# A change to a kernel

A Trainium2 kernel in Tile. Each change is traced through the code before it is run; then its result is given, and at the end why.

## The inputs

From the reference program:

~~~python
D_MODEL = 1024
BATCH = 1
SEQ = 1024
DEPTH = 1
N_HEADS = 8
HEAD_DIM = 64
ATTN_WIDTH = N_HEADS * HEAD_DIM
IDX_HEADS = 8
IDX_DIM = 64
TOPK_MAX = 256
Q_BLOCK = 64
POOL_WIDTH = D_MODEL - ATTN_WIDTH
POOL_WINDOWS = (2, 4, 8, 16)
N_POOL_GROUPS = len(POOL_WINDOWS)
POOL_GROUP_DIM = POOL_WIDTH // N_POOL_GROUPS
D_FF = -(-8 * D_MODEL // (3 * 256)) * 256
ROPE_THETA = 10000.0
LN_EPS = 1e-5
ALPHA = (2.0 * DEPTH) ** 0.25
BETA = (8.0 * DEPTH) ** -0.25
N_MOD = 6
IN_SPLITS = (ATTN_WIDTH, ATTN_WIDTH, ATTN_WIDTH, POOL_WIDTH,
             IDX_HEADS * IDX_DIM, IDX_DIM, IDX_HEADS)
W_IN_COLS = sum(IN_SPLITS)
kernel_name = "hymba_dsa_pool_deepnorm_adaln"
_drawn_inputs = setup_inputs
def setup_inputs(seed: int = 0) -> dict:
    key = jax.random.key(seed)
    ks = jax.random.split(key, 16)
    f32 = jnp.float32
    x = jax.random.normal(ks[0], (BATCH, SEQ, D_MODEL), f32)
    c = jax.random.normal(ks[1], (BATCH, D_MODEL), f32)
    w_mod = jax.random.normal(ks[2], (DEPTH, D_MODEL, N_MOD * D_MODEL), f32) * (0.5 * D_MODEL ** -0.5)
    b_mod = 0.02 * jax.random.normal(ks[3], (DEPTH, N_MOD * D_MODEL), f32)
    col_scale = np.concatenate([
        np.full(ATTN_WIDTH, 1.0), np.full(ATTN_WIDTH, 1.0),
        np.full(ATTN_WIDTH, BETA), np.full(POOL_WIDTH, BETA),
        np.full(IDX_HEADS * IDX_DIM, 1.0), np.full(IDX_DIM, 1.0), np.full(IDX_HEADS, 1.0)
    ]).astype(np.float32) * (D_MODEL ** -0.5)
    w_in = jax.random.normal(ks[4], (DEPTH, D_MODEL, W_IN_COLS), f32) * jnp.asarray(col_scale)
    w_pool = jax.random.normal(ks[5], (DEPTH, N_POOL_GROUPS, POOL_GROUP_DIM, POOL_GROUP_DIM), f32) * (POOL_GROUP_DIM ** -0.5)
    pool_scale = 1.0 + 0.1 * jax.random.normal(ks[6], (DEPTH, POOL_WIDTH), f32)
    w_o = jax.random.normal(ks[7], (DEPTH, D_MODEL, D_MODEL), f32) * (BETA * D_MODEL ** -0.5)
    ln1_g = 1.0 + 0.02 * jax.random.normal(ks[8], (DEPTH, D_MODEL), f32)
    ln1_b = 0.02 * jax.random.normal(ks[9], (DEPTH, D_MODEL), f32)
    w_gate = jax.random.normal(ks[10], (DEPTH, D_MODEL, D_FF), f32) * (D_MODEL ** -0.5)
    w_up = jax.random.normal(ks[11], (DEPTH, D_MODEL, D_FF), f32) * (BETA * D_MODEL ** -0.5)
    w_down = jax.random.normal(ks[12], (DEPTH, D_FF, D_MODEL), f32) * (BETA * D_FF ** -0.5)
    ln2_g = 1.0 + 0.02 * jax.random.normal(ks[13], (DEPTH, D_MODEL), f32)
    ln2_b = 0.02 * jax.random.normal(ks[14], (DEPTH, D_MODEL), f32)
    return {"x": x, "c": c, "w_mod": w_mod, "b_mod": b_mod, "w_in": w_in,
            "w_pool": w_pool, "pool_scale": pool_scale, "w_o": w_o,
            "ln1_g": ln1_g, "ln1_b": ln1_b, "w_gate": w_gate, "w_up": w_up,
            "w_down": w_down, "ln2_g": ln2_g, "ln2_b": ln2_b}
def setup_inputs(seed=0):
    import zlib
    import numpy as np
    out = dict(_drawn_inputs(seed))
    spreads = {}
    factors = {'b_mod': 8.0,
     'pool_scale': 8.0,
     'ln1_g': 8.841,
     'ln1_b': 8.357,
     'ln2_g': 7.54,
     'ln2_b': 7.87}
    for name, (base, spread) in spreads.items():
        noise = np.random.default_rng([zlib.crc32(name.encode()), seed]).standard_normal(out[name].shape)
        drawn = base * np.exp(spread * noise) if base else spread * noise
        out[name] = __import__('jax').numpy.asarray(drawn.astype(out[name].dtype))
    for name, factor in factors.items():
        out[name] = (out[name] * factor).astype(out[name].dtype)
    return out
~~~

## The kernel

This version passes the check below.

~~~python
import math
from contextlib import ExitStack
import numpy as np
import concourse.bass as bass
import concourse.tile as tile
from concourse import mybir
from concourse.masks import make_identity
from concourse._compat import with_exitstack
F32 = mybir.dt.float32
F32R = mybir.dt.float32r
I32 = mybir.dt.int32
I16 = mybir.dt.int16
U16 = mybir.dt.uint16
BF16 = mybir.dt.bfloat16
AF = mybir.ActivationFunctionType
ALU = mybir.AluOpType
P = 128
S = 1024
D = 1024
NT = S // P
KT = D // P
NH = 8
HD = 64
TOPK = 256
FF = 2816
NFT = FF // P
ALPHA = 2.0 ** 0.25
LN_EPS = 1e-5
WINDOWS = (2, 4, 8, 16)
BIG = 1.0e30
NEG = -3.0e38
NOT_TAKEN = -(2.0 ** 100)
STEP_A = 4.4
STEP_D = 2.6
GROUP_US = 6.0
UNIT_US = 4.0
def f_(ap):
    return ap.bitcast(F32)
@with_exitstack
def decoder_layer_kernel(
    ctx: ExitStack,
    tc: tile.TileContext,
    x_in, xT_in, c_in, cs_in, cnt_in, crow_in, wma_in, wmc_in, wmg_in, bcol_in, bg_in,
    wiq_in, wikw_in, wu_in, wq_in, wk_in, wv_in, wpool_in, pscale_in, wo_in,
    lncol_in, ln_in, wg_in, wup_in, wd_in, out, dbg=None,
):
    nc = tc.nc
    V, A, G, T, SP = nc.vector, nc.scalar, nc.gpsimd, nc.tensor, nc.sync
    area, at = {}, (nc.sbuf_base + 31) // 32 * 32
    for nm_, words in (("H", 16384), ("W", 8192), ("K", 8192), ("V", 8192), ("X", 8640), ("R", 3072),
                       ("G", 1024), ("T", 2048), ("C", 1280)):
        area[nm_] = at
        at += 4 * words
    nc.alloc_sbuf_tensor("arena", [P, (at - nc.sbuf_base) // 4], F32)
    ps2 = ctx.enter_context(tc.tile_pool(name="ps2", bufs=2, space=bass.MemoryType.PSUM))
    ps1 = ctx.enter_context(tc.tile_pool(name="ps1", bufs=4, space=bass.MemoryType.PSUM))
    def buf(where, off, n, name, dt=F32):
        return nc.alloc_sbuf_tensor_at(f"{name}_{where}{off}", [P, n], dt, offset=area[where] + 4 * off).ap()
    n_ps = [0]
    def psA(nm="pa"):
        n_ps[0] += 1
        return ps1.tile([P, 512], F32, tag="ps1", name=f"{nm}_{n_ps[0]}")
    def psB(nm="pb"):
        n_ps[0] += 1
        return ps2.tile([P, 1024], F32, tag="ps2", name=f"{nm}_{n_ps[0]}")
    def dump(name, ap, r=False):
        if dbg is not None and name in dbg:
            SP.dma_start(dbg[name], ap)
    hT = [buf("H", k * 2048, 2048, "hT", F32R) for k in range(KT)]
    WS = [buf("W", k * 2048, 2048, "ws", F32R) for k in range(4)]
    RAW = [buf("R", i * 1024, 1024, "raw") for i in range(3)]
    GR = buf("G", 0, 1024, "gr")
    XS = buf("X", 0, 4224, "score")
    C = buf("C", 0, 768, "const")
    att, atm = buf("C", 768, 256, "att"), buf("C", 1024, 256, "atm")
    co = [0]
    def const(n):
        a = C[:, co[0] : co[0] + n]
        co[0] += n
        assert co[0] <= 768
        return a
    ccol = const(8)
    silc = const(8)
    bcol = const(32)
    SP.dma_start(ccol, c_in)
    ident = const(128)
    make_identity(nc, ident)
    ones = const(128)
    G.memset(ones, 1.0)
    cmask = const(256)
    G.memset(cmask, 0.0)
    G.affine_select(cmask[:, 128:256], cmask[:, 128:256], pattern=[[-1, P]], compare_op=ALU.is_ge,
                    fill=-BIG, base=0, channel_multiplier=1)
    lnc = const(16)
    m1 = const(16)
    m2 = const(16)
    h2c = const(16)
    wq8 = const(64)
    pscale = const(4)
    cnt = const(64)
    n_raw = [0]
    def raw_slot():
        n_raw[0] += 1
        return RAW[(n_raw[0] - 1) % 3]
    def split(dst, raw, n, lo_eng=None):
        A.activation(dst[:, 0:n], raw, AF.Copy)
        (lo_eng or V).tensor_tensor(dst[:, n : 2 * n], raw, f_(dst[:, 0:n]), ALU.subtract)
    def load_w(dst, src, lo_eng=None):
        raw = raw_slot()
        SP.dma_start(raw, src)
        split(dst, raw, 1024, lo_eng)
    def hh(k, lo, t0, n):
        b = 1024 if lo else 0
        return hT[k][:, b + t0 : b + t0 + n]
    def ww(k, lo, c0, n):
        b = (1024 if lo else 0) + (k % 2) * 512
        return WS[k // 2][:, b + c0 : b + c0 + n]
    SPLITS = ((0, 0), (0, 1), (1, 0))
    def mm_k(ps, lhs, rhs, ks):
        for k in ks:
            for m, (a, b) in enumerate(SPLITS):
                T.matmul(ps, lhs(k, a), rhs(k, b), start=(k == 0 and m == 0), stop=(k == KT - 1 and m == 2))
    ikst = buf("V", 4608, 1024, "ikst")
    wik = buf("K", 0, 1152, "wik", F32R)
    wmr = [buf("K", 2048 + i * 2048, 2048, "wm") for i in range(3)]
    xtr = [buf("V", i * 1024, 1024, "xt") for i in range(7)]
    wik_raw = buf("X", 5248, 576, "wikraw")
    srow = buf("X", 4224, 1024, "srow")
    SP.dma_start(srow, crow_in.to_broadcast([P, 1024]))
    A.activation(srow, srow, AF.Silu)
    psq = {}
    pb0, pb1 = psB("iq"), psB("iq")
    psq[2], psq[3] = pb0[:, 0:512], pb0[:, 512:1024]
    psq[4], psq[5] = pb1[:, 0:512], pb1[:, 512:1024]
    psq[6] = psA("iq")
    psk = [psA("ik"), psA("ik")]
    def wikk(k, lo):
        b = (576 if lo else 0) + k * 72
        return wik[:, b : b + 72]
    def dot(wm, col):
        V.tensor_tensor_reduce(wm, wm, srow, 1.0, 0.0, ALU.mult, ALU.add, col)
    for j in range(KT):
        wm = wmr[j % 3]
        for hf in range(2):
            SP.dma_start(wm[:, hf * 1024 : (hf + 1) * 1024], wma_in[j][:, hf * 1024 : (hf + 1) * 1024])
        xt = xtr[j % 7]
        SP.dma_start(xt, xT_in[j])
        if j == 0:
            SP.dma_start(bcol, bcol_in)
        if j % 2 == 0:
            raw_iq = raw_slot()
            SP.dma_start(raw_iq, wiq_in[j // 2])
        if j == 0:
            SP.dma_start(wik_raw, wikw_in)
        mj = m1[:, 2 * j : 2 * j + 2]
        for hf in range(2):
            dot(wm[:, hf * 1024 : (hf + 1) * 1024], mj[:, hf : hf + 1])
        V.tensor_tensor(mj, mj, bcol[:, 2 * j : 2 * j + 2], ALU.add)
        V.tensor_scalar(mj[:, 0:1], mj[:, 0:1], 1.0, None, ALU.add)
        A.activation(hT[j][:, 0:1024], xt, AF.Identity, bias=mj[:, 1:2], scale=mj[:, 0:1])
        V.tensor_scalar(xt, xt, mj[:, 0:1], mj[:, 1:2], ALU.mult, ALU.add)
        V.tensor_tensor(hT[j][:, 1024:2048], xt, f_(hT[j][:, 0:1024]), ALU.subtract)
        if j % 2 == 0:
            split(WS[j // 2], raw_iq, 1024, G)
        if j == 0:
            split(wik, wik_raw, 576)
        for t in range(2, 7):
            mm_k(psq[t], lambda k, a: hh(k, a, t * P, P), lambda k, b: ww(k, b, 0, 512), [j])
        for c in range(2):
            mm_k(psk[c][0:72, :], lambda k, b: wikk(k, b), lambda k, a: hh(k, a, c * 512, 512), [j])
    dump("m1", m1)
    cs = GR
    SP.dma_start(cs, cs_in)
    csv = cs.rearrange("p (t two d) -> p t two d", two=2, d=64)
    V.tensor_scalar(silc, ccol, -1.0, None, ALU.mult)
    A.activation(silc, silc, AF.Exp)
    V.tensor_scalar(silc, silc, 1.0, None, ALU.add)
    V.reciprocal(silc, silc)
    V.tensor_tensor(silc, silc, ccol, ALU.mult)
    def rope(eng, dst, tmp, src, cosv, sinv):
        sv = src.rearrange("p n (two d) -> p n two d", two=2)
        tv = tmp.rearrange("p n (two d) -> p n two d", two=2)
        s4 = sinv.rearrange("p n (two d) -> p n two d", two=2)
        eng.tensor_tensor(tv, sv[:, :, ::-1, :], s4, ALU.mult)
        eng.tensor_tensor(dst, src, cosv, ALU.mult)
        eng.tensor_tensor(dst, dst, tmp, ALU.add)
    def bc(ap, n):
        return ap.unsqueeze(1).to_broadcast([P, n, 64])
    v3 = lambda ap: ap.rearrange("p (n d) -> p n d", d=64)
    def rope_tok(eng, raw, tmp, t):
        rope(eng, v3(raw), v3(tmp), v3(raw), bc(csv[:, t, 0, :], 8), bc(csv[:, t, 1, :], 8))
    iqraw = buf("V", 0, 3072, "iqraw")
    iqtmp = buf("V", 3072, 512, "iqtmp")
    ql2 = buf("V", 3584, 1024, "ql", F32R)
    rbr = buf("V", 5632, 1536, "rope")
    q_d = tc.dram_tile([NT, P, 512], F32, name="q_d")
    pool_d = tc.dram_tile([4, P, S], F32, name="pool_d")
    ptmp = buf("C", 768, 512, "ptmp")
    n_rb = [0]
    def rope_pool(t, pp):
        raw = rbr[:, (n_rb[0] % 3) * 512 : (n_rb[0] % 3) * 512 + 512]
        n_rb[0] += 1
        A.activation(raw, pp, AF.Copy)
        rope_tok(G, raw, ptmp, t)
        return raw
    def proj_pieces(t, w0=0):
        pp = psA("pj")
        def piece(k0):
            return lambda: mm_k(pp, lambda k, a: hh(k, a, t * P, P), lambda k, b: ww(k, b, 0, 512), [k0, k0 + 1])
        return pp, [piece(k0) for k0 in range(0, KT, 2)]
    q_spill = []
    raws = {}
    def q_evac(t, pp):
        q_spill.append((t, rope_pool(t, pp)))
    def q_flush(keep):
        while len(q_spill) > keep:
            t, raw = q_spill.pop(0)
            SP.dma_start(q_d[t], raw)
    def iq_take(i):
        A.activation(iqraw[:, (i - 2) * 512 : (i - 1) * 512], psq[i], AF.Copy)
    def iq_raw(i):
        return iqraw[:, (i - 2) * 512 : (i - 1) * 512]
    pp7, pcs7 = proj_pieces(7)
    psq[7] = pp7
    macc = buf("X", 5504, 1024, "modacc")
    MRING = [buf("T", 0, 1024, "modraw"), buf("T", 1024, 1024, "modraw"), buf("X", 6528, 1024, "modraw"),
             buf("V", 7168, 1024, "modraw")]
    n_m = [0]
    def mring():
        n_m[0] += 1
        return MRING[n_m[0] % 4]
    def gate_acc(row, acc, ring, ahead):
        slots = []
        def load(k):
            if k < KT:
                wm = ring()
                SP.dma_start(wm, wmg_in[row, k])
                slots.append(wm)
        for k in range(ahead):
            load(k)
        for k in range(KT):
            load(k + ahead)
            if k == 0:
                V.tensor_scalar(acc, slots[k], silc[:, 0:1], None, ALU.mult)
            else:
                V.scalar_tensor_tensor(acc, slots[k], silc[:, k : k + 1], acc, ALU.mult, ALU.add)
            yield
    def mods():
        SP.dma_start(lnc, lncol_in)
        slots = []
        def load(u):
            if u < 16:
                wm = mring()
                SP.dma_start(wm, wmc_in[u // 8, u % 8])
                slots.append(wm)
        for u in range(3):
            load(u)
        for u in range(16):
            load(u + 3)
            dot(slots[u], m2[:, u : u + 1])
            yield
        V.tensor_tensor(m2, m2, bcol[:, 16:32], ALU.add)
        V.scalar_tensor_tensor(h2c[:, 0:8], m2[:, 8:16], 1.0, lnc[:, 0:8], ALU.add, ALU.mult)
        V.scalar_tensor_tensor(h2c[:, 8:16], m2[:, 8:16], 1.0, lnc[:, 8:16], ALU.add, ALU.mult)
        V.tensor_tensor(h2c[:, 8:16], h2c[:, 8:16], m2[:, 0:8], ALU.add)
        yield from gate_acc(0, macc, mring, 3)
    mod_steps = mods()
    for kp in range(3):
        raws[kp] = raw_slot()
        SP.dma_start(raws[kp], wq_in[kp])
    for _ in range(4):
        next(mod_steps)
    pcs7[0]()
    pcs7[1]()
    for c in range(2):
        A.activation(ikst[0:72, c * 512 : (c + 1) * 512], psk[c][0:72, :], AF.Copy)
    pk = [psA("ikt"), psA("ikt")]
    for t in range(NT):
        T.transpose(pk[t // 4][:, (t % 4) * 128 : (t % 4) * 128 + 72], ikst[0:72, t * P : (t + 1) * P], ident[0:72, 0:72])
    pcs7[2]()
    pcs7[3]()
    iq_take(2)
    ikr = buf("X", 5248, 512, "ikr")
    ikt = buf("X", 5760, 512, "ikt")
    for c in range(2):
        pv = pk[c].rearrange("p (t d) -> p t d", d=128)
        rope(V, v3(ikr)[:, c * 4 : c * 4 + 4], v3(ikt)[:, c * 4 : c * 4 + 4], pv[:, :, 0:64],
             csv[:, c * 4 : c * 4 + 4, 0, :], csv[:, c * 4 : c * 4 + 4, 1, :])
        V.tensor_scalar(wq8.rearrange("p (t h) -> p t h", h=8)[:, c * 4 : c * 4 + 4, :], pv[:, :, 64:72],
                        float(np.float32(8.0 ** -0.5)), None, ALU.mult)
    rope_tok(V, iq_raw(2), iqtmp, 2)
    for _ in range(8):
        next(mod_steps)
    for kp in range(3):
        split(WS[kp], raws[kp], 1024, V if kp == 1 else G)
    raws[3] = raw_slot()
    SP.dma_start(raws[3], wq_in[3])
    for i in range(3, 7):
        iq_take(i)
    split(WS[3], raws[3], 1024)
    iq_take(7)
    for i in range(3, NT):
        rope_tok(G, iq_raw(i), ptmp, i)
    qpend = []
    pp, pcs = proj_pieces(0)
    pcs[0]()
    pcs[1]()
    ikE = buf("K", 2048, 1024, "ikE", F32R)
    ikO = buf("K", 3072, 1024, "ikO", F32R)
    qa2 = buf("K", 0, 2048, "qa", F32R)
    rrr = buf("K", 4096, 4096, "relu")
    def q_transpose(src):
        pt = psA("qT")
        for pr in range(4):
            T.transpose(pt[:, pr * P : (pr + 1) * P], src[:, pr * P : (pr + 1) * P], ident)
        return pt
    def q_operands(pt, qa, ql):
        pv = pt.rearrange("p (r t) -> p r t", t=P)
        qv = qa.rearrange("p (r e t) -> p r e t", e=2, t=P)
        A.activation(qv[0:64, :, 0, :], pv[0:64], AF.Copy)
        A.activation(qv[64:128, :, 1, :], pv[64:128], AF.Copy)
        A.activation(qv[64:128, :, 0, :], pv[0:64], AF.Copy)
        A.activation(qv[0:64, :, 1, :], pv[64:128], AF.Copy)
        lv = ql.rearrange("p (r t) -> p r t", t=P)
        V.tensor_tensor(lv[0:64], pv[0:64], f_(qv[0:64, :, 0, :]), ALU.subtract)
        V.tensor_tensor(lv[64:128], pv[64:128], f_(qv[64:128, :, 1, :]), ALU.subtract)
    def chunks(n):
        return [(c, min(512, n - c)) for c in range(0, n, 512)]
    def scores_pair(ps_e, ps_o, qa, ql, pr, kE, kO, n):
        for ps_, e, ks in ((ps_e, 0, kE), (ps_o, 1, kO)):
            for c0, w in chunks(n):
                T.matmul(ps_[:, c0 : c0 + w], qa[:, (2 * pr + e) * P : (2 * pr + e + 1) * P], ks[:, c0 : c0 + w],
                         start=True, stop=False)
        for c0, w in chunks(n):
            for ps_, e, ks in ((ps_e, 0, kE), (ps_o, 1, kO)):
                rows = slice(64 * e, 64 * e + 64)
                T.matmul(ps_[:, c0 : c0 + w], ql[rows, pr * P : (pr + 1) * P], ks[rows, c0 : c0 + w],
                         start=False, stop=True)
    pt2 = q_transpose(iq_raw(2))
    for c in range(2):
        pt = psA("ikT")
        for t in range(4):
            T.transpose(pt[0:64, t * P : (t + 1) * P], ikr[:, (c * 4 + t) * 64 : (c * 4 + t + 1) * 64], ident)
        cc = slice(c * 512, (c + 1) * 512)
        A.activation(ikE[0:64, cc], pt[0:64, :], AF.Copy)
        A.activation(ikO[64:128, cc], pt[0:64, :], AF.Copy)
        V.tensor_tensor(ikE[64:128, cc], pt[0:64, :], f_(ikE[0:64, cc]), ALU.subtract)
        V.tensor_tensor(ikO[0:64, cc], pt[0:64, :], f_(ikE[0:64, cc]), ALU.subtract)
    dump("ikr", ikr)
    dump("wq8", wq8)
    def iq_ops(i):
        return qa2[:, (i % 2) * 1024 : (i % 2) * 1024 + 1024], ql2[:, (i % 2) * 512 : (i % 2) * 512 + 512]
    q_operands(pt2, *iq_ops(2))
    pcs[2]()
    pcs[3]()
    qpend.append((0, pp))
    s_off, o = {}, 0
    for i in range(2, NT):
        s_off[i] = o
        o += P * (i + 1)
    assert o == 4224
    def score(i):
        return XS[:, s_off[i] : s_off[i] + P * (i + 1)]
    n_rr = [0]
    qt = [1, None, []]
    def q_piece():
        if not qt[2]:
            if qt[0] >= NT:
                return
            qt[1], qt[2] = proj_pieces(qt[0])
        qt[2].pop(0)()
        if not qt[2]:
            qpend.append((qt[0], qt[1]))
            qt[0] += 1
    for i in range(2, NT):
        n = P * (i + 1)
        qa, ql = iq_ops(i)
        sc = score(i)
        for pr in range(4):
            pe, po = psB("lg"), psB("lg")
            scores_pair(pe, po, qa, ql, pr, ikE, ikO, n)
            q_piece()
            if pr == 1 and i + 1 < NT:
                nxt = q_transpose(iq_raw(i + 1))
            for e, pp in ((0, pe), (1, po)):
                h = 2 * pr + e
                rr = rrr[:, (n_rr[0] % 4) * 1024 : (n_rr[0] % 4) * 1024 + n]
                n_rr[0] += 1
                A.activation(rr, pp[:, 0:n], AF.Relu, scale=0.125)
                w1 = wq8[:, i * 8 + h : i * 8 + h + 1]
                if h == 0:
                    V.tensor_scalar(sc, rr, w1, 0.0, ALU.mult, ALU.add)
                else:
                    V.scalar_tensor_tensor(sc, rr, w1, sc, ALU.mult, ALU.add)
            next(mod_steps, None)
            if pr == 1 and i + 1 < NT:
                q_operands(nxt, *iq_ops(i + 1))
            if pr == 2 and qpend:
                q_flush(1)
                q_evac(*qpend.pop(0))
        dg = sc[:, n - P : n]
        G.affine_select(dg, dg, pattern=[[-1, P]], compare_op=ALU.is_ge, fill=NEG, base=0, channel_multiplier=1)
        dump(f"score{i}", sc)
    keysA = {2: (0, 192), 3: (192, 256), 4: (448, 320), 5: (768, 384)}
    kA = buf("X", 4224, 1152, "keysA")
    kD = buf("T", 0, 960, "keysD")
    junkD = buf("T", 960, 512, "junkD").bitcast(BF16)
    junkA = buf("T", 1472, 384, "junkA").bitcast(BF16)
    colsA = buf("X", 5376, 128, "colsA")
    colsD = buf("X", 8576, 64, "colsD")
    keys = {i: kA[:, o : o + w].bitcast(I16) for i, (o, w) in keysA.items()}
    keys[6], keys[7] = kD[:, 0:448].bitcast(I16), kD[:, 448:960].bitcast(I16)
    biased = set()
    def bisect(tiles, cols, on_act, step):
        nt = len(tiles)
        col = lambda q: cols[:, q * 4 : q * 4 + nt]
        cntc, kp, sg, cand, pr, M, ng, th, ib, thr = (col(q) for q in range(10))
        kv = {i: keys[i] for i in tiles}
        one = lambda c, m: c[:, m : m + 1]
        for m, i in enumerate(tiles):
            V.tensor_scalar(junkD[:, 0 : P * (i + 1)], score(i), 0.0, 0.0, ALU.is_ge, ALU.add, accum_out=one(cntc, m))
            yield 1.2 * i / 7
        V.tensor_scalar(pr, cntc, float(TOPK), None, ALU.is_ge)
        V.tensor_scalar(sg, pr, 2.0, -1.0, ALU.mult, ALU.add)
        for m, i in enumerate(tiles):
            n = P * (i + 1)
            V.tensor_scalar(one(kp, m), one(pr, m), -float(2 * TOPK - 1 - n), -float(n - TOPK + 1), ALU.mult, ALU.add)
        for m, i in enumerate(tiles):
            sc = score(i)
            V.tensor_scalar(sc, sc, one(sg, m), None, ALU.mult)
            hv = sc.bitcast(I16).rearrange("p (n two) -> p n two", two=2)
            V.tensor_copy(kv[i], hv[:, :, 1])
            if on_act:
                V.tensor_scalar(one(thr, m), one(kp, m), -2.0, -float(P * (i + 1)), ALU.mult, ALU.add)
            yield 1.2 * i / 7
        def search_v(bits, base, low):
            V.memset(cand, float(1 << (bits - 1)))
            for b in range(bits - 1, -1, -1):
                for m, i in enumerate(tiles):
                    dt = U16 if low else I16
                    V.tensor_scalar(junkD[:, 0 : P * (i + 1)].bitcast(dt), kv[i].bitcast(dt), one(cand, m), one(base, m),
                                    ALU.is_ge, ALU.add, accum_out=one(cntc, m))
                yield 0.0
                V.tensor_scalar(pr, cntc, 0.0, float(1 << b), ALU.is_ge, ALU.mult)
                off = -float(1 << (b - 1)) if b > 0 else -1.0
                V.scalar_tensor_tensor(cand, pr, off, cand, ALU.add, ALU.add)
                yield step
        def search_a(bits, low):
            V.memset(cand, 0.5 - float(1 << (bits - 1)))
            for b in range(bits - 1, -1, -1):
                for m, i in enumerate(tiles):
                    A.activation(junkA[:, 0 : P * (i + 1)], kv[i].bitcast(U16 if low else I16), AF.Sign, bias=one(cand, m),
                                 accum_out=one(cntc, m))
                yield 0.6 * step
                V.tensor_tensor(pr, cntc, thr, ALU.is_ge)
                V.tensor_scalar(pr, pr, -float(1 << b), float(1 << (b - 1)) if b > 0 else 1.0, ALU.mult, ALU.add)
                V.tensor_tensor(cand, cand, pr, ALU.add)
                yield 0.4 * step
            V.tensor_scalar(cand, cand, -1.0, 0.5, ALU.mult, ALU.add)
        yield from (search_a(15, False) if on_act else search_v(15, kp, False))
        V.tensor_copy(M, cand)
        for m, i in enumerate(tiles):
            V.tensor_scalar(junkD[:, 0 : P * (i + 1)].bitcast(I16), kv[i], one(M, m), one(kp, m), ALU.is_gt, ALU.add,
                            accum_out=one(ng, m))
            lv = score(i).bitcast(U16).rearrange("p (n two) -> p n two", two=2)
            V.scalar_tensor_tensor(kv[i].bitcast(U16), kv[i], one(M, m), lv[:, :, 0], ALU.is_equal, ALU.mult)
            if on_act:
                V.tensor_scalar(one(thr, m), one(ng, m), -2.0, -float(P * (i + 1)), ALU.mult, ALU.add)
            yield 1.8 * i / 7
        yield from (search_a(16, True) if on_act else search_v(16, ng, True))
        V.tensor_copy(ib.bitcast(I32), M)
        V.tensor_scalar(ib.bitcast(I32), ib.bitcast(I32), 16, None, ALU.logical_shift_left)
        V.tensor_copy(th.bitcast(I32), cand)
        V.tensor_tensor(th.bitcast(I32), th.bitcast(I32), ib.bitcast(I32), ALU.bitwise_or)
        V.tensor_tensor(M, th, sg, ALU.mult)
        for m, i in enumerate(tiles):
            n = P * (i + 1)
            sc = score(i)
            T1 = one(M, m)
            eq, lt = kv[i].bitcast(BF16), junkD[:, 0:n]
            V.tensor_scalar(sc, sc, one(sg, m), None, ALU.mult)
            V.tensor_scalar(eq, sc, T1, None, ALU.is_equal)
            V.tensor_scalar(lt, sc, T1, float(TOPK - n), ALU.is_lt, ALU.add, accum_out=one(ng, m))
            V.tensor_scalar(sc, lt, NOT_TAKEN, None, ALU.mult)
            V.tensor_scalar(one(ng, m), one(ng, m), -0.5, None, ALU.add)
            yield 3.0 * i / 7
            V.tensor_tensor_scan(lt[:, ::-1], eq[:, ::-1], eq[:, ::-1], one(ng, m), ALU.add, ALU.bypass)
            V.scalar_tensor_tensor(eq, lt, 0.0, eq, ALU.is_lt, ALU.mult)
            yield 2.5 * i / 7
            V.scalar_tensor_tensor(sc, eq, NOT_TAKEN, sc, ALU.mult, ALU.add)
            dump(f"bias{i}", sc)
            biased.add(i)
            yield 1.2 * i / 7
    streams = [[1.0, bisect([4, 5], colsA[:, 0:64], True, STEP_A)], [2.0, bisect([2, 3], colsA[:, 64:128], True, STEP_A)],
               [0.0, bisect([7, 6], colsD, False, STEP_D)]]
    clock = [0.0]
    def advance():
        st = min(streams, key=lambda a: a[0])
        try:
            st[0] += next(st[1])
        except StopIteration:
            streams.remove(st)
    def need(i):
        while i not in biased:
            advance()
    def bg(us):
        clock[0] += us
        while streams and min(a[0] for a in streams) < clock[0]:
            advance()
    SP.dma_start(pscale, pscale_in)
    SP.dma_start(cnt, cnt_in)
    wps = buf("X", 7552, 1024, "wps", F32R)
    PADW = 1040
    ub = [buf("V", i * PADW, PADW, "ub") for i in range(3)]
    phi, plo = buf("V", 3120, 1024, "phi", F32R), buf("V", 4144, 1024, "plo", F32R)
    KR = buf("K", 0, 8192, "kr", F32R)
    VR = buf("V", 0, 8192, "vr", F32R)
    kst = KR.rearrange("p (h s) -> p h s", s=S)
    vst = VR.rearrange("p (t h two d) -> p t h two d", h=NH, two=2, d=HD)
    def u_mm(g, c):
        pp = psA("u")
        mm_k(pp, lambda k, b: ww(k, b, g * P, P), lambda k, a: hh(k, a, c * 512, 512), range(KT))
        return pp
    u_cur = {}
    def u_take(g, c, pp):
        own = ub[(0, 2, 0, 1)[g]]
        A.activation(own[:, 16 + c * 512 : 16 + (c + 1) * 512], pp, AF.Copy)
        if c == 0:
            return
        cur, via = own, ((1,), (0, 1), (2, 1, 2), (0, 2, 0, 2))[g]
        for s in range(g + 1):
            nxt = ub[via[s]]
            sh = 1 << s
            G.tensor_tensor(nxt[:, 16:PADW], cur[:, 16:PADW], cur[:, 16 - sh : PADW - sh], ALU.add)
            cur = nxt
        G.tensor_tensor(cur[:, 16:32], cur[:, 16:32], cnt[:, g * 16 : (g + 1) * 16], ALU.mult)
        u_cur[g] = cur, own
    def u_split(g):
        cur, own = u_cur[g]
        V.scalar_tensor_tensor(cur[:, 16:PADW], cur[:, 16:PADW], 1.0 / WINDOWS[g], own[:, 16:PADW], ALU.mult, ALU.subtract)
        A.activation(phi, cur[:, 16:PADW], AF.Copy)
        V.tensor_tensor(plo, cur[:, 16:PADW], f_(phi), ALU.subtract)
    def u_pool(g):
        pout = raw_slot()
        for c in range(2):
            po = psA("po")
            c0 = slice(c * 512, (c + 1) * 512)
            for n_, (wl, xs) in enumerate(((0, phi), (512, phi), (0, plo))):
                T.matmul(po, wps[:, wl + g * P : wl + (g + 1) * P], xs[:, c0], start=n_ == 0, stop=n_ == 2)
            A.activation(pout[:, c * 512 : (c + 1) * 512], po, AF.Copy, scale=pscale[:, g : g + 1])
        SP.dma_start(pool_d[g], pout)
        dump(f"pool{g}", pout)
    def k_transpose(t, raw):
        pt = psA("kT")
        for pr in range(4):
            T.transpose(pt[:, pr * P : (pr + 1) * P], raw[:, pr * P : (pr + 1) * P], ident)
        pv = pt.rearrange("p (r t) -> p r t", t=P)
        kv = kst[:, :, t * P : (t + 1) * P].rearrange("p (r e) t -> p r e t", e=2)
        A.activation(kv[0:64, :, 0, :], pv[0:64], AF.Copy)
        A.activation(kv[64:128, :, 1, :], pv[64:128], AF.Copy)
        V.tensor_tensor(kv[64:128, :, 0, :], pv[0:64], f_(kv[0:64, :, 0, :]), ALU.subtract)
        V.tensor_tensor(kv[0:64, :, 1, :], pv[64:128], f_(kv[64:128, :, 1, :]), ALU.subtract)
    def v_take(t, pp):
        A.activation(vst[:, t, :, 0, :], v3(pp), AF.Copy)
        V.tensor_tensor(vst[:, t, :, 1, :], v3(pp), f_(vst[:, t, :, 0, :]), ALU.subtract)
    def gate_fin(dst, acc, row, base):
        SP.dma_start(base, bg_in[row : row + 1, :].to_broadcast([P, 1024]))
        for c in range(2):
            pm = psA("gt")
            cc = slice(c * 512, (c + 1) * 512)
            T.matmul(pm, ones, acc[:, cc], start=True, stop=True)
            V.tensor_tensor(dst[:, cc], base[:, cc], pm, ALU.add)
    def w_loads(w_in):
        for kp in range(3):
            raws[kp] = raw_slot()
            SP.dma_start(raws[kp], w_in[kp])
    def w_splits(w_in):
        for kp in range(3):
            split(WS[kp], raws[kp], 1024, G if kp % 2 else V)
        raws[3] = raw_slot()
        SP.dma_start(raws[3], w_in[3])
        split(WS[3], raws[3], 1024, G)
    late = {}
    def at_(slot, f):
        late.setdefault(slot, []).append(f)
    while qt[2] or qt[0] < NT:
        q_piece()
    w_loads(wu_in)
    for i in range(3):
        G.memset(ub[i][:, 0:16], 0.0)
    w_splits(wu_in)
    while qpend:
        q_flush(1)
        q_evac(*qpend.pop(0))
    wp_raw = raw_slot()
    SP.dma_start(wp_raw[:, 0:512], wpool_in)
    split(wps, wp_raw[:, 0:512], 512)
    at_(1, lambda: q_flush(0))
    groups = [("u", g, c) for g in range(4) for c in range(2)] + [("k", t, 0) for t in range(NT)] + [("v", t, 0) for t in range(NT)]
    for n_, (kind, a, b) in enumerate(groups):
        if kind == "u":
            pp = u_mm(a, b)
            at_(n_ + 1, lambda a=a, b=b, pp=pp: u_take(a, b, pp))
            if b == 1:
                at_(n_ + 2, lambda a=a: u_split(a))
                at_(n_ + 4, lambda a=a: u_pool(a))
        elif kind == "k":
            pp, pcs = proj_pieces(a)
            for f in pcs:
                f()
            def take(t, pp, slot):
                raw = rope_pool(t, pp)
                at_(slot + 1, lambda: k_transpose(t, raw))
            at_(n_ + 1, lambda a=a, pp=pp, n_=n_: take(a, pp, n_ + 1))
        else:
            pp, pcs = proj_pieces(a)
            for f in pcs:
                f()
            at_(n_ + 1, lambda a=a, pp=pp: v_take(a, pp))
        if n_ == 6:
            w_loads(wk_in)
        if n_ == 7:
            w_splits(wk_in)
        if n_ == 14:
            w_loads(wv_in)
        if n_ == 15:
            w_splits(wv_in)
        for f in late.pop(n_, []):
            f()
        if n_ == 20:
            bgrow = buf("X", 6528, 1024, "bgrow")
            gate_fin(GR, macc, 0, bgrow)
        bg(GROUP_US)
    last = len(groups)
    stat = buf("X", 8448, 128, "stat")
    n_st = [0]
    def stat_cols(n):
        o = n_st[0]
        n_st[0] = (o + n) % 128 if o + n + n <= 128 else 0
        return stat[:, o : o + n]
    ptb = [buf("H", e * 4096, 4096, "pT", F32R) for e in (0, 1)]
    smr = buf("H", 8192, 4096, "sm")
    qabs = [buf("H", 12288 + i * 1536, 1536, "qab", F32R) for i in (0, 1)]
    qabw = [buf("W", i * 2048, 1536, "qab", F32R) for i in (0, 1)]
    def qab(i):
        b = {3: qabs, 2: qabw, 1: qabs}.get(i // 2)
        return b[i % 2] if b else VR[:, 4096 + (i % 2) * 1536 : 4096 + (i % 2) * 1536 + 1536]
    qops = {}
    def q_load(i):
        raw = raw_slot()[:, 0:512]
        SP.dma_start(raw, q_d[i])
        return raw
    def q_make(i, raw, pt=None):
        b = qab(i)
        qops[i] = (b[:, 0:1024], b[:, 1024:1536])
        q_operands(pt if pt is not None else q_transpose(raw), *qops[i])
    for s_ in (last, last + 1):
        if s_ == last:
            qr = {i: q_load(i) for i in (7, 6)}
            qp = {i: q_transpose(qr[i]) for i in (7, 6)}
        for f in late.pop(s_, []):
            f()
    assert not late, late
    for i in (7, 6):
        q_make(i, qr[i], qp[i])
    def cat_slot(g):
        return WS[g]
    units = [(g, pr, i) for g in (3, 2, 1, 0) for pr in range(4) for i in (2 * g + 1, 2 * g)]
    n_sp = [0]
    live = {}
    def u_scores(u):
        g, pr, i = u
        n = P * (i + 1)
        qa, ql = qops[i]
        pse, pso = psB("s"), psB("s")
        scores_pair(pse, pso, qa, ql, pr, kst[:, 2 * pr, :], kst[:, 2 * pr + 1, :], n)
        live[u] = [pse, pso]
    def u_exp(u):
        g, pr, i = u
        n = P * (i + 1)
        if i > 1:
            need(i)
        bias = cmask[:, 128:256] if i == 0 else cmask if i == 1 else score(i)
        o_ = []
        for pp in live[u]:
            o = (n_sp[0] % 4) * 1024
            n_sp[0] += 1
            sm = smr[:, o : o + n]
            st = stat_cols(2)
            V.tensor_tensor_reduce(sm, pp[:, 0:n], bias, -0.125, 3.0e38, ALU.add, ALU.min, st[:, 0:1])
            A.activation(sm, sm, AF.Exp, bias=st[:, 0:1], scale=-1.0, accum_out=st[:, 1:2])
            o_.append((sm, st))
        live[u] = o_
    def u_norm(u):
        for sm, st in live[u]:
            V.reciprocal(st[:, 1:2], st[:, 1:2])
        for sm, st in live[u]:
            G.tensor_scalar(sm, sm, st[:, 1:2], 0.0, ALU.mult, ALU.add)
    def u_trans(u):
        g, pr, i = u
        for e, (sm, st) in enumerate(live.pop(u)):
            pts = ptb[e].rearrange("p (two j q) -> p two j q", two=2, j=8)
            for j0 in range(0, i + 1, 4):
                m = min(4, i + 1 - j0)
                pt = psA("pT")
                for j in range(m):
                    T.transpose(pt[:, j * P : (j + 1) * P], sm[:, (j0 + j) * P : (j0 + j + 1) * P], ident)
                pv = pt[:, 0 : m * P].rearrange("p (j q) -> p j q", q=P)
                q0 = (i % 2) * P
                hi = pts[:, 0, j0 : j0 + m, q0 : q0 + P]
                lo = pts[:, 1, j0 : j0 + m, q0 : q0 + P]
                A.activation(hi, pv, AF.Copy)
                V.tensor_tensor(lo, pv, f_(hi), ALU.subtract)
    def pair_pv(g, pr):
        po = psA("o")
        J = 2 * g + 1
        for e in (0, 1):
            h = 2 * pr + e
            oo = po[:, e * 256 : (e + 1) * 256]
            pt = ptb[e].rearrange("p (two j q) -> p two j q", two=2, j=8)
            if J == 1:
                seq = [(0, 0, 0), (1, 0, P), (1, 1, P), (0, 1, 0)]
            else:
                seq = [(0, 0, 0)] + [(J, b, P) for b in (0, 1)] + [(0, 1, 0)] + [(j, b, 0) for j in range(1, J) for b in (0, 1)]
            for m, (j, b, q0) in enumerate(seq):
                T.matmul(oo[:, q0:256], VR[:, j * 1024 + h * 128 : j * 1024 + (h + 1) * 128], pt[:, b, j, q0:256],
                         start=(m == 0), stop=(m == len(seq) - 1))
        return po
    def pair_cat(g, pr, po):
        A.activation(atm[0:64, :], po[64:128, 0:256], AF.Copy)
        A.activation(atm[64:128, :], po[0:64, 256:512], AF.Copy)
        V.tensor_tensor(att[0:64, :], po[0:64, 0:256], atm[0:64, :], ALU.add)
        V.tensor_tensor(att[64:128, :], po[64:128, 256:512], atm[64:128, :], ALU.add)
        ca = cat_slot(g)
        G.tensor_scalar(ca[:, pr * 256 : (pr + 1) * 256], att, 1.0, 0.0, ALU.mult, ALU.add)
        G.tensor_tensor(ca[:, 1024 + pr * 256 : 1024 + (pr + 1) * 256], att, f_(ca[:, pr * 256 : (pr + 1) * 256]), ALU.subtract)
    WO = [VR[:, 2048:4096]] + [KR[:, q * 2048 : (q + 1) * 2048] for q in range(4)] + [VR[:, 4096:6144], VR[:, 6144:8192], VR[:, 0:2048]]
    wo_raw = {}
    def wo_load(k):
        wo_raw[k] = raw_slot()
        SP.dma_start(wo_raw[k], wo_in[k])
        G.tensor_tensor(wo_raw[k], wo_raw[k], GR, ALU.mult)
    def wo_split(k):
        split(WO[k], wo_raw[k], 1024)
    u_scores(units[0])
    u_exp(units[0])
    nu = len(units)
    for n_, u in enumerate(units):
        g, pr, i = u
        u_norm(u)
        if n_ + 1 < nu:
            u_scores(units[n_ + 1])
            u_exp(units[n_ + 1])
        po = None
        if i % 2 == 1 and n_ > 0:
            g_, pr_, _ = units[n_ - 1]
            po = (g_, pr_, pair_pv(g_, pr_))
        if po:
            pair_cat(*po)
        u_trans(u)
        if g > 0 and i % 2 == 0 and pr in (1, 2):
            t = 2 * (g - 1) + (1 if pr == 1 else 0)
            q_make(t, q_load(t))
        if g == 0 and n_ == nu - 7:
            wo_load(0)
        if g == 0 and n_ == nu - 5:
            wo_split(0)
            wo_load(1)
            wo_load(2)
        if n_ < nu - 8:
            bg(UNIT_US)
    bg(1e9)
    wo_split(1)
    wo_split(2)
    pair_cat(0, 3, pair_pv(0, 3))
    for k in range(3, KT):
        wo_load(k)
        wo_split(k)
    plt = buf("H", 0, 8192, "plT", F32R)
    plr = [buf("H", 8192 + q * 1024, 1024, "plraw") for q in range(4)]
    for q in range(4):
        SP.dma_start(plr[q], pool_d[q])
    XR = [buf("X", t * 1024, 1024, "res") for t in range(NT)]
    ORDER = [7, 6, 5, 4, 3, 2, 1, 0]
    for t in ORDER:
        SP.dma_start(XR[t], x_in[t * P : (t + 1) * P, :])
    for q in range(4):
        dst = plt.rearrange("p (g two k t) -> p g two k t", two=2, k=4, t=256)
        src = plr[q].rearrange("p (g t) -> p g t", t=256)
        A.activation(dst[:, :, 0, q, :], src, AF.Copy)
        V.tensor_tensor(dst[:, :, 1, q, :], src, f_(dst[:, :, 0, q, :]), ALU.subtract)
    def cat_op(k, lo, t):
        g, q0 = t // 2, (t % 2) * P
        if k < 4:
            b = lo * 1024 + k * 256 + q0
            return WS[g][:, b : b + P]
        b = g * 2048 + lo * 1024 + (k - 4) * 256 + q0
        return plt[:, b : b + P]
    def layer_norm_tile(z):
        c = stat_cols(24)
        st, mv, v = c[:, 0:12], c[:, 12:14], c[:, 14:15]
        y, a, nm = c[:, 15:16], c[:, 16:17], c[:, 17:18]
        for hf in range(2):
            V.bn_stats(st[:, hf * 6 : (hf + 1) * 6], z[:, hf * 512 : (hf + 1) * 512])
        V.bn_aggr(mv, st)
        V.tensor_scalar(v, mv[:, 1:2], LN_EPS, None, ALU.add)
        V.tensor_scalar(y.bitcast(I32), v.bitcast(I32), 1, None, ALU.logical_shift_right)
        V.tensor_scalar(y.bitcast(I32), y.bitcast(I32), -1.0, 1597463007.0, ALU.mult, ALU.add)
        for _ in range(4):
            V.scalar_tensor_tensor(a, y, v, y, ALU.mult, ALU.mult)
            V.tensor_scalar(a, a, -0.5, 1.5, ALU.mult, ALU.add)
            V.tensor_tensor(y, y, a, ALU.mult)
        V.scalar_tensor_tensor(nm, mv[:, 0:1], -1.0, y, ALU.mult, ALU.mult)
        A.activation(z, z, AF.Identity, bias=nm, scale=y)
    h2T = [buf("H", 0, 8192, "h2", F32R), buf("H", 8192, 8192, "h2", F32R)]
    def h2(k, lo, t0, n):
        b = k * 1024 + lo * 512 + t0 % 512
        return h2T[t0 // 512][:, b : b + n]
    def wo_mm(pp, t, k, c):
        for m, (a, b) in enumerate(SPLITS):
            T.matmul(pp, cat_op(k, a, t), WO[k][:, b * 1024 + c * 512 : b * 1024 + (c + 1) * 512],
                     start=(k == 0 and m == 0), stop=(k == KT - 1 and m == 2))
    def wo_evac(t, c, pp):
        z = XR[t][:, c * 512 : (c + 1) * 512]
        V.scalar_tensor_tensor(z, z, float(np.float32(ALPHA)), pp, ALU.mult, ALU.add)
    def make_h2(t):
        z = XR[t]
        tmp = RAW[2]
        hv = h2T[t // 4].rearrange("p (k two t) -> p k two t", two=2, t=512)
        tt = (t % 4) * P
        for c in range(2):
            pt = psA("xT")
            for k in range(4):
                T.transpose(pt[:, k * P : (k + 1) * P], z[:, (4 * c + k) * P : (4 * c + k + 1) * P], ident)
            for k in range(4):
                kk = 4 * c + k
                s_, b_ = h2c[:, kk : kk + 1], h2c[:, 8 + kk : 9 + kk]
                A.activation(h2(kk, 0, t * P, P), pt[:, k * P : (k + 1) * P], AF.Identity, bias=b_, scale=s_)
                V.tensor_scalar(tmp[:, kk * P : (kk + 1) * P], pt[:, k * P : (k + 1) * P], s_, b_, ALU.mult, ALU.add)
        V.tensor_tensor(hv[:, :, 1, tt : tt + P], tmp.rearrange("p (k t) -> p k t", t=P), f_(hv[:, :, 0, tt : tt + P]), ALU.subtract)
    n_g = [0]
    def g2_ring():
        n_g[0] += 1
        return RAW[n_g[0] % 2]
    first = {}
    pw = psB("wo")
    first[(7, 0)], first[(7, 1)] = pw[:, 0:512], pw[:, 512:1024]
    pw = psB("wo")
    first[(6, 0)], first[(6, 1)] = pw[:, 0:512], pw[:, 512:1024]
    first[(5, 0)], first[(5, 1)] = psA("wo"), psA("wo")
    for k in range(KT):
        for t in (7, 6, 5):
            for c in range(2):
                wo_mm(first[(t, c)], t, k, c)
    for t in (7, 6, 5):
        for c in range(2):
            wo_evac(t, c, first[(t, c)])
        layer_norm_tile(XR[t])
        dump(f"xn{t}", XR[t])
    g2 = gate_acc(1, GR, g2_ring, 1)
    ready = [7, 6, 5]
    for t in (4, 3, 2, 1, 0):
        ps_ = []
        for c in range(2):
            pp = psA("wo")
            for k in range(KT):
                wo_mm(pp, t, k, c)
            ps_.append(pp)
            if ready and ready[0] >= 4:
                make_h2(ready.pop(0))
        for c in range(2):
            wo_evac(t, c, ps_[c])
        layer_norm_tile(XR[t])
        dump(f"xn{t}", XR[t])
        ready.append(t)
        for _ in range(2):
            next(g2, None)
    tmpA = buf("C", 768, 512, "fftmp")
    TRr = [buf("T", 0, 2048, "gw0", F32R)]
    tmpr = [buf("T", q * 512, 512, "fftmp") for q in range(4)]
    def act_slot(f):
        return WS[f % 4]
    def wd_slot(f):
        return VR[:, (f % 4) * 2048 : (f % 4 + 1) * 2048]
    def gw_slot(f):
        return TRr[0] if f == 0 else KR[:, (f % 2) * 4096 : (f % 2) * 4096 + 2048]
    def uw_slot(f):
        return KR[:, (f % 2) * 4096 + 2048 : (f % 2) * 4096 + 4096]
    n_t = [0]
    def ff_mm(ps_, w_, c):
        for k in range(KT):
            for m, (a, b) in enumerate(SPLITS):
                T.matmul(ps_, w_[:, a * 1024 + k * P : a * 1024 + (k + 1) * P],
                         h2(k, b, c * 512, 512), start=(k == 0 and m == 0), stop=(k == KT - 1 and m == 2))
    def ff_act(f, c, pp):
        if n_t[0] < 2:
            tmp = tmpA
        else:
            tmp = tmpr[n_t[0] % 4]
        n_t[0] += 1
        A.activation(tmp, pp[:, 0:512], AF.Silu)
        V.tensor_tensor(tmp, tmp, pp[:, 512:1024], ALU.mult)
        sl = act_slot(f)
        hi, lo = sl[:, c * 512 : (c + 1) * 512], sl[:, 1024 + c * 512 : 1024 + (c + 1) * 512]
        A.activation(hi, tmp, AF.Copy)
        G.tensor_tensor(lo, tmp, f_(hi), ALU.subtract)
    def gate_up(f, c):
        pp = psB("gu")
        ff_mm(pp[:, 0:512], gw_slot(f), c)
        ff_mm(pp[:, 512:1024], uw_slot(f), c)
        ff_act(f, c, pp)
    def load_gu(f):
        load_w(gw_slot(f), wg_in[f], V)
        load_w(uw_slot(f), wup_in[f], V)
    def load_down(f):
        raw = raw_slot()
        SP.dma_start(raw, wd_in[f])
        G.tensor_tensor(raw, raw, GR, ALU.mult)
        split(wd_slot(f), raw, 1024)
    for _ in g2:
        pass
    load_w(gw_slot(0), wg_in[0], V)
    load_w(uw_slot(0), wup_in[0], V)
    make_h2(ready.pop(0))
    make_h2(ready.pop(0))
    pp = psB("gu")
    ff_mm(pp[:, 0:512], gw_slot(0), 1)
    make_h2(ready.pop(0))
    ff_mm(pp[:, 512:1024], uw_slot(0), 1)
    make_h2(ready.pop(0))
    ff_act(0, 1, pp)
    load_gu(1)
    gate_up(1, 1)
    brow = raw_slot()
    gate_fin(GR, GR, 1, brow)
    gate_up(0, 0)
    load_down(0)
    gate_up(1, 0)
    load_down(1)
    lnb = buf("W", 3 * 2048, 2048, "lnb")
    SP.dma_start(lnb, ln_in[0:1, :].to_broadcast([P, 2048]))
    for t in ORDER:
        V.tensor_tensor(XR[t], XR[t], lnb[:, 0:1024], ALU.mult)
        G.tensor_tensor(XR[t], XR[t], lnb[:, 1024:2048], ALU.add)
    def down(fs, init, fin):
        for t in ORDER:
            for c in range(2):
                pp = psA("dn")
                for fi, f in enumerate(fs):
                    for m, (a, b) in enumerate(SPLITS):
                        T.matmul(pp, act_slot(f)[:, a * 1024 + t * P : a * 1024 + (t + 1) * P],
                                 wd_slot(f)[:, b * 1024 + c * 512 : b * 1024 + (c + 1) * 512],
                                 start=(fi == 0 and m == 0), stop=(fi == len(fs) - 1 and m == 2))
                z = XR[t][:, c * 512 : (c + 1) * 512]
                if init:
                    V.scalar_tensor_tensor(z, z, float(np.float32(ALPHA)), pp, ALU.mult, ALU.add)
                else:
                    V.tensor_tensor(z, z, pp, ALU.add)
            if fin:
                z = XR[t]
                layer_norm_tile(z)
                V.tensor_tensor(z, z, lnb2[:, 0:1024], ALU.mult)
                G.tensor_tensor(z, z, lnb2[:, 1024:2048], ALU.add)
                SP.dma_start(out[t * P : (t + 1) * P, :], z)
    groups = [list(range(2 * i, 2 * i + 2)) for i in range(9)] + [[18, 19, 20, 21]]
    pend = [0, 1]
    for fs in groups[1:]:
        for f in fs:
            load_gu(f)
            gate_up(f, 1)
            gate_up(f, 0)
            load_down(f)
            if pend is not None:
                down(pend, pend[0] == 0, False)
                pend = None
        pend = fs
    lnb2 = buf("K", 0, 2048, "lnb2")
    SP.dma_start(lnb2, ln_in[1:2, :].to_broadcast([P, 2048]))
    down(pend, False, True)
def host_layout(inputs):
    a = {k: np.asarray(v) for k, v in inputs.items()}
    f = np.ascontiguousarray
    x = a["x"][0]
    wmod = a["w_mod"][0].reshape(8, P, 6, 8, P)
    wmt = a["w_mod"][0].T.reshape(6, 8, P, D)
    bmod = a["b_mod"][0].reshape(6, 8, P)
    win = a["w_in"][0]
    pos = np.arange(S, dtype=np.float32)
    ex = (-np.arange(0, HD, 2, dtype=np.float32) / np.float32(HD)).astype(np.float64)
    inv = (10000.0 ** ex).astype(np.float32)
    ang = (pos[:, None] * inv[None, :]).astype(np.float64)
    cos, sin = np.cos(ang).astype(np.float32), np.sin(ang).astype(np.float32)
    cs = np.concatenate([cos, cos, -sin, sin], axis=1)
    cnt = np.ones((4, 16), np.float32)
    for g, w in enumerate(WINDOWS):
        for t in range(16):
            cnt[g, t] = np.float32(w) / np.float32(min(t + 1, w))
    pair = lambda w: f(w.reshape(4, 2, P, 512).transpose(0, 2, 1, 3).reshape(4, P, 1024))
    return {
        "x": f(x),
        "xT": f(x.T.reshape(8, P, S)),
        "c": f(a["c"][0].reshape(8, P).T),
        "cs": f(cs.reshape(8, P, 128).transpose(1, 0, 2).reshape(P, 1024)),
        "cnt": f(np.broadcast_to(cnt.reshape(1, 64), (P, 64))),
        "crow": f(a["c"][0].reshape(1, D)),
        "wma": f(np.stack([wmt[1], wmt[0]], axis=2).reshape(8, P, 2048)),
        "wmc": f(wmt[3:5]),
        "wmg": f(np.stack([wmod[:, :, 2], wmod[:, :, 5]]).reshape(2, 8, P, 1024)),
        "bcol": f(np.concatenate([np.stack([bmod[1].T, bmod[0].T], axis=2).reshape(P, 16), bmod[3].T, bmod[4].T], axis=1)),
        "bg": f(np.stack([bmod[2].reshape(-1), bmod[5].reshape(-1)])),
        "wiq": pair(win[:, 2048:2560]),
        "wikw": f(win[:, 2560:2632].reshape(8, P, 72).transpose(1, 0, 2).reshape(P, 576)),
        "wu": pair(win[:, 1536:2048]),
        "wq": pair(win[:, 0:512]),
        "wk": pair(win[:, 512:1024]),
        "wv": pair(win[:, 1024:1536]),
        "wpool": f(a["w_pool"][0].transpose(1, 0, 2).reshape(P, 512)),
        "pscale": f(a["pool_scale"][0].reshape(4, P).T),
        "wo": f(a["w_o"][0].reshape(8, P, 1024)),
        "lncol": f(np.concatenate([a["ln1_g"][0].reshape(8, P).T, a["ln1_b"][0].reshape(8, P).T], axis=1)),
        "ln": f(np.stack([np.concatenate([a["ln1_g"][0], a["ln1_b"][0]]), np.concatenate([a["ln2_g"][0], a["ln2_b"][0]])])),
        "wg": f(a["w_gate"][0].reshape(8, P, NFT, P).transpose(2, 1, 0, 3).reshape(NFT, P, 1024)),
        "wup": f(a["w_up"][0].reshape(8, P, NFT, P).transpose(2, 1, 0, 3).reshape(NFT, P, 1024)),
        "wd": f(a["w_down"][0].reshape(NFT, P, 1024)),
    }
_INS = ["x", "xT", "c", "cs", "cnt", "crow", "wma", "wmc", "wmg", "bcol", "bg", "wiq", "wikw", "wu", "wq", "wk", "wv",
        "wpool", "pscale", "wo", "lncol", "ln", "wg", "wup", "wd"]
def kernel(**inputs):
    import concourse.bacc as _bacc
    import concourse.tile as _tile
    from concourse import mybir as _mybir
    from concourse.bass_utils import run_bass_kernel_spmd as _run
    nc = _bacc.Bacc("TRN2", target_bir_lowering=False, num_devices=1, dynamic_dma_scratch_size=1024)
    host = host_layout(inputs)
    arrays, args = {}, []
    for name in _INS:
        a = host[name]
        arrays[f"in_{name}_dram"] = a
        args.append(nc.dram_tensor(f"in_{name}_dram", a.shape, _mybir.dt.from_np(a.dtype), kind="ExternalInput").ap())
    args.append(nc.dram_tensor("out_0_dram", (S, D), _mybir.dt.float32, kind="ExternalOutput").ap())
    with _tile.TileContext(nc) as tc:
        decoder_layer_kernel(tc, *args)
    r = _run(nc, [arrays], core_ids=[0])
    return r.results[0]["out_0_dram"].reshape(1, S, D)
~~~

## The check

Each version is built for the chip and then run in the instruction-level simulator with its race detector on. The run must end, and the outputs must be finite and agree with the reference within bounds. A version can fail by a data race, a semaphore race, a deadlock, NaN or inf, wrong values, a read of memory that it has not written, or a refusal by the build. The simulator fills memory that was never written with NaN and refuses most reads of bytes that still belong to an earlier tile. Tile gives a tile its slot at its first write; tiles of one tag take their slots in the order in which the code first writes them, while other ready work may be reordered; a deadlock over slots is found when the kernel is built.

## Change 1, to the kernel above

~~~diff
--- before.py
+++ after.py
@@ -192,7 +192,7 @@
     iqraw = buf("V", 0, 3072, "iqraw")
     iqtmp = buf("V", 3072, 512, "iqtmp")
     ql2 = buf("V", 3584, 1024, "ql", F32R)
-    rbr = buf("V", 5632, 1536, "rope")
+    rbr = buf("V", 5616, 1536, "rope")
     q_d = tc.dram_tile([NT, P, 512], F32, name="q_d")
     pool_d = tc.dram_tile([4, P, S], F32, name="pool_d")
     ptmp = buf("C", 768, 512, "ptmp")
@@ -511,7 +511,7 @@
     SP.dma_start(cnt, cnt_in)
     wps = buf("X", 7552, 1024, "wps", F32R)
     PADW = 1040
-    ub = [buf("V", i * PADW, PADW, "ub") for i in range(3)]
+    ub = [buf("V", i * PADW, PADW, "ub") for i in range(3)] + [buf("V", 7152, PADW, "ub")]
     phi, plo = buf("V", 3120, 1024, "phi", F32R), buf("V", 4144, 1024, "plo", F32R)
     KR = buf("K", 0, 8192, "kr", F32R)
     VR = buf("V", 0, 8192, "vr", F32R)
@@ -527,11 +527,11 @@
         A.activation(own[:, 16 + c * 512 : 16 + (c + 1) * 512], pp, AF.Copy)
         if c == 0:
             return
-        cur, via = own, ((1,), (0, 1), (2, 1, 2), (0, 2, 0, 2))[g]
+        cur, via = own, ((1,), (3, 1), (3, 2, 3), (2, 0, 2, 0))[g]
         for s in range(g + 1):
             nxt = ub[via[s]]
             sh = 1 << s
-            G.tensor_tensor(nxt[:, 16:PADW], cur[:, 16:PADW], cur[:, 16 - sh : PADW - sh], ALU.add)
+            (G if s else V).tensor_tensor(nxt[:, 16:PADW], cur[:, 16:PADW], cur[:, 16 - sh : PADW - sh], ALU.add)
             cur = nxt
         G.tensor_tensor(cur[:, 16:32], cur[:, 16:32], cnt[:, g * 16 : (g + 1) * 16], ALU.mult)
         u_cur[g] = cur, own
@@ -586,7 +586,7 @@
     while qt[2] or qt[0] < NT:
         q_piece()
     w_loads(wu_in)
-    for i in range(3):
+    for i in range(4):
         G.memset(ub[i][:, 0:16], 0.0)
     w_splits(wu_in)
     while qpend:
~~~

### Trace

1. The hunks, in order.
 - `rbr` moves from V words 5632..7168 to 5616..7152.
 - `ub` gains a fourth buffer at V words 7152..8192.
 - `via` in `u_take` becomes `((1,), (3, 1), (3, 2, 3), (2, 0, 2, 0))`, and the s=0 add goes to VectorE.
 - The pad memset covers four buffers.
 - No PSUM bank, pool tag or explicit semaphore is touched.

2. Placement. `ub[3]` ends at 7152+1040 = 8192, exactly the V area's end. `rbr` holds three 512-word slots at 5616, 6128 and 6640, the last ending at 7152, where `ub[3]` begins. `ub[0..2]` cover 0..3120, `phi` 3120..4144 and `plo` 4144..5168, so `rbr` clears them all. Byte offsets 22464 and 28608 are multiples of 32. The names `rope_V5616` and `ub_V7152` are new and distinct. There is room.

3. Does the moved `rbr` hit `ikst`? `ikst` is V 4608..5632, so words 5616..5632 are its columns 1008..1023. They are written by the `A.activation(ikst[0:72, ...])` copies and read by the t=7 transpose into `pk[1]`. The first `rope_pool` comes from `q_evac` in the score loop at i=2, pr=2, much later in the code. Its ScalarE write must wait for that TensorE read. Tile orders overlapping accesses from its access history, and the kernel already lays differently named buffers over these bytes (`xtr[5]` is 5120..6144, under `ikst`). `ikst` has no reader after those transposes, so its data is not lost.

4. Does `ub[3]` destroy a live `modraw`? `MRING[3]` is V 7168..8192. `mods` yields 16 dots plus 8 gate steps, 24 in all. It is advanced 4, then 8, then up to 24 times in the score loop (6 tiles times 4 pairs), so it ends during the first half of the scores. Its last `modraw` read, by VectorE, precedes the first body write of `ub[3]` in the code, and that first write is itself on VectorE. The memset touches only 7152..7168, which `modraw` does not use. Nothing there is still wanted.

5. Are the pads initialized and kept? `for i in range(4): G.memset(ub[i][:, 0:16], 0.0)` writes all four before the groups loop. Every later ub write begins at column 16 or beyond. The largest shift is 8, so the lowest read is column 8. Late `rope_pool` writes stop at 7152, so they miss the pad of `ub[3]`. Shift reads never reach unwritten bytes.

6. Slot times. Group n = 2g+c; take runs at n+1, split at 2g+3, pool at 2g+5. Within a slot, order is insertion order.
 - Slot 2: take(0,1), ub0→ub1. Slot 3: split(0) reads ub1 and ub0, then take(1,0) fills half of ub2.
 - Slot 4: take(1,1), ub2→ub3→ub1. ub1 was released by split(0).
 - Slot 5: pool(0), split(1) on ub1 and ub2, then take(2,0) into ub0.
 - Slot 6: take(2,1), ub0→ub3→ub2→ub3. Is ub2 still the `own` of g=1? split(1) read it in slot 5, so it is free.
 - Slot 7: pool(1), split(2) on ub3 and ub0, then take(3,0) into ub1, last read by split(1).
 - Slot 8: take(3,1), ub1→ub2→ub0→ub2→ub0. ub0 was g=2's `own`, consumed in slot 7.
 - Slot 9: pool(2), then split(3) on ub0 and ub1. Slot 11: pool(3).
 
 Every pool precedes the next split's overwrite of `phi` and `plo`.

7. Window sums. Each step's source differs from its target, so no in-place shifted add arises. The counts are 1, 2, 3 and 4 adds, with shifts 1, 2, 4 and 8, giving windows 2, 4, 8 and 16. The final `cur` is ub1, ub1, ub3, ub0, never equal to `own` (ub0, ub2, ub0, ub1). The values are unchanged.

8. The VectorE add has fp32 SBUF operands on partitions 0..127, both inputs starting in one quadrant, so the Trainium skill's VectorE hang condition for differing quadrants does not arise. Its neighbours: ScalarE wrote `own`, GpSimd reads the result next. These are cross-engine dependencies on plain access patterns, which Tile turns into waits. Sharing the port with GpSimd costs time only.

9. Later use of the bytes. `v_take(6)` and `v_take(7)` write VR 6144..8192 at slots 23 and 24, long after split(3) in slot 9. `k_transpose(7)` at slot 17 reads `rbr` before `v_take(5)` at slot 22. Spilled q rows leave by `q_flush(0)` in slot 1, and their DMA reads are tracked against later `rbr` writes.

10. Weighing. No fault was found. The riskiest access is take(2,1) writing ub2 while g=1 might need it; the line `at_(n_ + 2, lambda a=a: u_split(a))` puts split(1) in slot 5, before slot 6. The forecast is a pass; the remaining doubt is the order of aliased bytes, which the tracked accesses cover.

Verdict before the run: it passes the check (chance of passing: 94 in 100).

### Result

The version passed the check.

## Why change 1 passed

A near version read memory that it had not written, or went out of bounds:

~~~text
RuntimeError: Attempt to read data for sbuf tensor rope_V5632_385 (id: 44) accessed memory that's potentially conflicting with
  - ub_V7152_1157 (line 58, id: 67)
~~~

From that version to this one:

~~~diff
--- before.py
+++ after.py
@@ -193,5 +193,5 @@
     iqtmp = buf("V", 3072, 512, "iqtmp")
     ql2 = buf("V", 3584, 1024, "ql", F32R)
-    rbr = buf("V", 5632, 1536, "rope")
+    rbr = buf("V", 5616, 1536, "rope")
     q_d = tc.dram_tile([NT, P, 512], F32, name="q_d")
     pool_d = tc.dram_tile([4, P, S], F32, name="pool_d")
~~~

The easiest place to break was the boundary between `rbr` and the new `ub[3]`. The line that keeps it right is `rbr = buf("V", 5616, 1536, "rope")`: its third 512-word slot is 6640..7152, and `buf("V", 7152, PADW, "ub")` starts where it ends.

The near version left `rbr` at 5632, so that slot was 6656..7168 and shared 16 words, 7152..7168, with the pad of `ub[3]`. When `G.memset(ub[i][:, 0:16], 0.0)` stands in the code, the score loop has evacuated q rows 0 to 5 and `q_spill` still holds rows 4 and 5. Row 5 sits in slot 5 % 3 = 2. Its `SP.dma_start(q_d[t], raw)` comes only later, in the `q_flush(1)` before row 7 is evacuated. The memset therefore claims columns 496..511 of a row not yet stored. The message names `rope_V5632` as read and `ub_V7152` as conflicting; that the read is row 5's store is likely, since no instruction is named.

The rule is the message's, and the check's: most reads of bytes that another tile has taken are refused. The rotation in `via` also holds: each group's `cur` and `own` are rewritten by a later group only after the `u_split` that reads them.

On a chip. No chip run of this version is shown, and a pass in the simulator leaves that open.

The trace in hindsight. Step 2 decided it: the third `rbr` slot ends at 7152, "where `ub[3]` begins". Step 5 adds that late `rope_pool` writes miss the pad. Neither considers the opposite direction, the memset landing on a spilled row, which is what the near version most likely met.

Step 9 is false in "Spilled q rows leave by `q_flush(0)` in slot 1": only rows 6 and 7 do; rows 0 to 5 leave through `q_flush(1)`.

Step 10 ranks the reuse of ub2 as riskiest; the near run shows the 16-word boundary was the tight place. The slot times in step 6 recount correctly.

The pass settles, for the simulator, the doubt about aliased bytes. No step rested on left-out lines.

To carry over. When a new buffer is placed beside a rotating one in a hand-laid area, compare the end of the last rotating slot with the new start, and find which rows are still waiting for their store when the new buffer's first write, here a pad memset, is issued.
